# A change to a kernel

A Trainium2 kernel in Tile for eight cores. Each change is traced through the code before it is run; then its result is given, and at the end why.

## The inputs

From the reference program:

~~~python
D_MODEL = 1024
BATCH = 1
SEQ = 1024
DEPTH = 1
EPS = 1e-6
SSM_WIDTH = 512
SSM_GROUP = 16
SSM_GROUPS = SSM_WIDTH // SSM_GROUP
SSM_STATE = 64
DT_MIN = 1e-3
DT_MAX = 1e-1
NSA_HEADS = 8
NSA_KV_HEADS = 2
GQA_RATIO = NSA_HEADS // NSA_KV_HEADS
HEAD_DIM = 64
NSA_WIDTH = NSA_HEADS * HEAD_DIM
KV_WIDTH = NSA_KV_HEADS * HEAD_DIM
CMP_LEN = 32
CMP_STRIDE = 16
CMP_HIDDEN = 256
SLC_LEN = 64
N_SEL = 16
N_LOCAL = 2
WINDOW = 512
Q_BLOCK = 128
BIG = 1e4
REL_BUCKETS = 32
REL_MAX_DIST = 128
D_FF = -(-8 * D_MODEL // (3 * 256)) * 256
IN_SIZES = [SSM_WIDTH, NSA_WIDTH] + [KV_WIDTH] * 6 + [3 * NSA_HEADS, 2 * D_MODEL]
IN_COLS = sum(IN_SIZES)
IN_SPLITS = [int(v) for v in np.cumsum(IN_SIZES)[:-1]]
kernel_name = "hybrid_s5_nsa_gated_block"
~~~

The reference program's inputs, by name, type and shape, before any split over the cores:

~~~text
x: bfloat16 [1, 1024, 1024]
norm_mix_g: bfloat16 [1, 1024]
w_in: bfloat16 [1, 1024, 3864]
ssm_a_re: bfloat16 [1, 32, 64]
ssm_a_im: bfloat16 [1, 32, 64]
ssm_log_dt: bfloat16 [1, 32]
ssm_b_re: bfloat16 [1, 32, 64, 16]
ssm_b_im: bfloat16 [1, 32, 64, 16]
ssm_c_re: bfloat16 [1, 32, 16, 64]
ssm_c_im: bfloat16 [1, 32, 16, 64]
ssm_d: bfloat16 [1, 512]
ssm_w_glu: bfloat16 [1, 512, 512]
w_up_ssm: bfloat16 [1, 512, 1024]
cmp_pos_k: bfloat16 [1, 32, 64]
cmp_pos_v: bfloat16 [1, 32, 64]
cmp_w1_k: bfloat16 [1, 2048, 256]
cmp_w2_k: bfloat16 [1, 256, 64]
cmp_w1_v: bfloat16 [1, 2048, 256]
cmp_w2_v: bfloat16 [1, 256, 64]
rel_bias: bfloat16 [32, 8]
w_up_nsa: bfloat16 [1, 512, 1024]
w_out: bfloat16 [1, 1024, 1024]
norm_ffn_g: bfloat16 [1, 1024]
w_ffn_gate: bfloat16 [1, 1024, 2816]
w_ffn_up: bfloat16 [1, 1024, 2816]
w_ffn_down: bfloat16 [1, 2816, 1024]
norm_final_g: bfloat16 [1024]
~~~

## The kernel

This version passes the check below. Parts that the changes do not touch are left out, as marked.

~~~python
import math
import numpy as np
import ml_dtypes
import concourse.bass as bass
from concourse import mybir
BF = mybir.dt.bfloat16
F32 = mybir.dt.float32
AF = mybir.ActivationFunctionType
OP = mybir.AluOpType
AX = mybir.AxisListType
NEG = -1e30
TWO_PI = 2.0 * math.pi
MAGIC = 12582912.0
EPS = 1e-6
GROUPS = [list(range(8))]
SBUF_BYTES = 207 * 1024
S5_BYTES = 52 * 1024
def input_shard_spec():
    a = ("core_a", "core_b", "hbm")
    return {
        "x": (None, a, None),
        "ssm_a_re": (None, a, None),
# ... lines 23 to 33 left out
def _bucket(d):
    n = np.maximum(d, 0)
    nf = np.maximum(n, 1).astype(np.float32)
    large = 16 + (np.log(nf / np.float32(16)) / np.float32(math.log(128 / 16)) * np.float32(16)).astype(np.int32)
    large = np.minimum(large, 31)
    return np.where(n < 16, n, large)
def _onehot(d):
    oh = np.zeros((33, d.size), np.float32)
    b = _bucket(d)
    ok = d >= 0
    oh[b[ok], np.nonzero(ok)[0]] += 1.0
    oh[31, ok] -= 1.0
    oh[32, ~ok] = 1.0
    return oh
def _bf(a):
    return np.ascontiguousarray(a).astype(ml_dtypes.bfloat16)
def kernel(tc, ins, outs):
    nc = tc.nc
    V, S, P, T, D = nc.vector, nc.scalar, nc.gpsimd, nc.tensor, nc.sync
# ... lines 53 to 56 left out
    b_, c_ = ar // 16, ar % 16
# ... lines 58 to 79 left out
    with (
        tc.sbuf_pool(name="all", bufs=1) as kp,
        tc.tile_pool(name="dram", bufs=1, space=bass.MemoryType.DRAM) as dp,
        tc.psum_pool(name="psb", bufs=2) as pb,
        tc.psum_pool(name="pss", bufs=4) as pss,
    ):
        def big(nm):
            return pb.tile([128, 1024], F32, name=nm, tag="big")
        def sm(nm, dt=F32):
            return pss.tile([128, 512 if dt == F32 else 1024], dt, name=nm, tag="sm")
        plan = {"phase": 0.0, "s5": 0.0}
        arenas = {"main": (0, SBUF_BYTES - S5_BYTES, []), "s5": (SBUF_BYTES - S5_BYTES, SBUF_BYTES, [])}
        def room(shape, dt, arena="main"):
            lo_, hi_, tiles = arenas[arena]
            n = int(np.prod(shape[1:])) * (4 if dt == F32 else 2)
            n = (n + 31) // 32 * 32
            at = lo_
            for lo, hi in sorted((o, o + s_) for o, s_, e_ in tiles if e_ >= plan["s5" if arena == "s5" else "phase"]) + [(hi_, hi_)]:
                if lo - at >= n:
                    return at, n
                at = max(at, hi)
            return None, n
        def sb(shape, dt, nm, end=9, arena="main"):
            off, n = room(shape, dt, arena)
            assert off is not None, (nm, n, plan["phase"])
            arenas[arena][2].append((off, n, end))
            return kp.tile(shape, dt, name=nm, offset=off, tag="at_" + nm, bufs=1)
        def phase(p):
            plan["phase"] = p
        x = sb([128, 1024], BF, "x")
        kk = sb([128, 8, 3, 128], BF, "kk")
# ... lines 111 to 113 left out
        hg = sb([128, 8, 64], BF, "hg")
        z = sb([128, 8, 64], BF, "z")
        oall = sb([128, 8, 64], BF, "oall")
        with tc.collective(replica_groups=GROUPS, shared_outs=[t_[:] for t_ in (kk, vv, qq, uq, hg, z, oall)], sems=7) as cc:
            sems = list(cc.sems)
            def exchange(dst, src, **pattern):
                sem = sems.pop(0)
                inc = cc.remote_dma_broadcast_einops(dst, src, remote_sem=sem, **pattern)
                cc.wait_inc(sem, inc, acquire=[dst])
            def a2a(dst, src, pattern):
                exchange(dst, src, rearrange=pattern)
# ... lines 125 to 127 left out
            def bulk(out, in_, depth=2, after=None):
                d_ = D.dma_start(out=out, in_=in_)
                if after is not None:
                    tc.add_manual_dep(d_.ins, after.ins.name, mybir.DependencyInfo(mybir.DependencyClass.Sync, mybir.DependencyReason.DATA), reason="bulk start")
                if len(chain) >= depth:
                    tc.add_manual_dep(d_.ins, chain[-depth].ins.name, mybir.DependencyInfo(mybir.DependencyClass.Sync, mybir.DependencyReason.DATA), reason="bulk chain")
                chain.append(d_)
# ... lines 135 to 150 left out
            CC = sb([64, 256], BF, "CC", 3.9)
# ... lines 152 to 165 left out
            Bx = sb([128, 4, 16], BF, "Bx", 3.9)
            bre = ins["ssm_b_re"][0].rearrange("g p c -> p g c")
            bim = ins["ssm_b_im"][0].rearrange("g p c -> p g c")
            P.dma_start(out=Bs[0:64], in_=bre)
            P.dma_start(out=Bs[64:128], in_=bim)
# ... lines 171 to 173 left out
            V.memset(tab[:], NEG)
            P.dma_start(out=tab[0:32, :], in_=ins["rel_bias"][:, :])
            oht = sb([33, 752], BF, "oht", 0)
            D.dma_start(out=oht[:], in_=d_oh[:, :])
# ... lines 178 to 183 left out
            post = sb([32, 128], BF, "post", 3.9)
            D.dma_start(out=post[:, 0:64], in_=ins["cmp_pos_k"][0])
            D.dma_start(out=post[:, 64:128], in_=ins["cmp_pos_v"][0])
            dvec = sb([128, 4], BF, "dvec", 3.9)
            mhalf = sb([128, 1], F32, "mhalf")
            V.memset(mhalf[:], -0.5)
            warm = sb([128, 1], F32, "warm")
            S.activation(warm[:], mhalf[:], AF.Exp)
            hpi = sb([128, 1], F32, "hpi", 4, arena="s5")
            V.memset(hpi[:], 0.5 * math.pi)
            w2m = sb([128, 8, 192], BF, "w2m", 4)
            P.memset(w2m[:], 0.0)
            vct = sb([128, 2, 64], BF, "vct", 4)
            P.memset(vct[:], 0.0)
            kct = sb([128, 64], BF, "kct", 4)
            P.memset(kct[:], 0.0)
            hx = sb([128, 64], F32, "hx", 1)
            P.memset(hx[:], 0.0)
            fz = sb([128, 128], BF, "fz", 4)
            P.memset(fz[:], 0.0)
            P.memset(fz[32:33, :], NEG)
            Gc = sb([128, 4, 129], BF, "Gc", 4, arena="s5")
            Gs = sb([128, 4, 129], BF, "Gs", 4, arena="s5")
            P.memset(Gc[:, :, 0:1], 0.0)
            P.memset(Gs[:, :, 0:1], 0.0)
            def rstd_of(src, nm, junk):
                ss = sb([128, 1], F32, "ss_" + nm)
                S.activation(junk, src, AF.Square, accum_out=ss[:])
                ms = sb([128, 1], F32, "ms_" + nm)
                V.tensor_scalar(ms[:], ss[:], 1.0 / 1024, EPS, OP.mult, OP.add)
                r = sb([128, 1], F32, "r_" + nm)
                P.tensor_tensor(r[:], ms[:], mhalf[:], OP.pow)
                return r
            wselt = sb([64, 4, 240], BF, "wselt", 4)
            D.dma_start(out=wselt[:], in_=d_w[0:64, :].rearrange("p (g c) -> p g c", g=4))
            w1bd = sb([128, 32, 128], BF, "w1bd", 1)
            P.memset(w1bd[0:64, :, 64:128], 0.0)
            P.memset(w1bd[64:128, :, 0:64], 0.0)
            for t, nm in enumerate(["cmp_w1_k", "cmp_w1_v"]):
                D.dma_start(out=w1bd[64 * t:64 * t + 64, :, 64 * t:64 * t + 64], in_=ins[nm][0].rearrange("(l d) h -> d l h", d=64))
            w2r = sb([128, 4, 64], BF, "w2r", 1)
            for t, nm in enumerate(["cmp_w2_k", "cmp_w2_v"]):
                D.dma_start(out=w2r[64 * t:64 * t + 64], in_=ins[nm][0].rearrange("(r h) d -> h r d", h=64))
            for b in range(8):
                D.dma_start(out=dvec[16 * b:16 * b + 16, :], in_=ins["ssm_d"][0].rearrange("(g c) -> c g", g=4))
            gsel = sb([128, 2], F32, "gsel", 1)
            d_gs = nc.inline_tensor(np.concatenate([np.tile(np.array([[1.0, 0.0]], np.float32), (4 * 128, 1)),
                                                    np.tile(np.array([[0.0, 1.0]], np.float32), (4 * 128, 1))]), name="c_gsel")
            pid = D.partition_id()
            D.dma_start(out=gsel[:], in_=d_gs[bass.ds(pid * 128, 128), :])
            wgu, wdt = {}, {}
            wgr = ins["w_ffn_gate"][0].rearrange("(p k) n -> p k n", k=8)
            wur = ins["w_ffn_up"][0].rearrange("(p k) n -> p k n", k=8)
            wdr = ins["w_ffn_down"][0].rearrange("(m p) n -> p m n", p=128)
            def ffn_tile(shape, nm, end):
                for arena in ("main", "s5"):
                    if (arena == "main" or plan["phase"] > 4) and room(shape, BF, arena)[0] is not None:
                        return sb(shape, BF, nm, end, arena)
                return None
            def ffn_loads():
                for c in range(11):
                    if c not in wgu:
                        t_ = ffn_tile([128, 2, 8, 256], "wgu%d" % c, 6.005 + 0.01 * c)
                        if t_ is None:
                            return
                        wgu[c] = t_
                        bulk(t_[:, 0], wgr[:, :, 256 * c:256 * c + 256])
                        bulk(t_[:, 1], wur[:, :, 256 * c:256 * c + 256])
                for c in range(11):
                    if c not in wdt:
                        t_ = ffn_tile([128, 2, 1024], "wd%d" % c, 6.505 + 0.01 * c)
                        if t_ is None:
                            return
                        wdt[c] = t_
                        bulk(t_[:], wdr[:, 2 * c:2 * c + 2])
            def sf(shape, nm, dt=F32):
                return sb(shape, dt, nm, 4, arena="s5")
            s5v = {}
            def s5_setup():
                are, aim = lam[:, 0:4], lam[:, 4:8]
                sh3 = [128, 4, 16]
                def rnd(dst, src, E=V):
                    k_ = sf(list(dst.shape), "rk%d" % rnd.n)
                    rnd.n += 1
                    E.tensor_scalar(k_[:], src, MAGIC, None, OP.add)
                    E.tensor_scalar(k_[:], k_[:], MAGIC, None, OP.subtract)
                    E.tensor_tensor(dst, src, k_[:], OP.subtract)
# ... lines 271 to 285 left out
                tj = sf([128, 4, 128], "tj")
                P.tensor_tensor(tj[:], f8r[:].unsqueeze(2).to_broadcast([128, 4, 128]), jrow.unsqueeze(1).to_broadcast([128, 4, 128]), OP.mult)
                angj = sf([128, 2, 512], "angj")
                tjf = tj[:].rearrange("p g n -> p (g n)")
                rnd(angj[:, 0], tjf, E=P)
                mg = sf(sh3, "mg")
                V.tensor_tensor(mg[:], xx[:].unsqueeze(2).to_broadcast(sh3), ncst.unsqueeze(1).to_broadcast(sh3), OP.mult)
                S.activation(mg[:], mg[:], AF.Exp)
                tn = sf(sh3, "tn")
                V.tensor_tensor(tn[:], ft[:].unsqueeze(2).to_broadcast(sh3), ncst.unsqueeze(1).to_broadcast(sh3), OP.mult)
                ang = sf([128, 2, 64], "ang")
                rnd(ang[:, 0], tn[:].rearrange("p g n -> p (g n)"))
                yr = sf([128, 8], "yr")
                rnd(yr[:, 0:4], ft[:])
                V.tensor_scalar(yr[:, 4:8], yr[:, 0:4], 0.5, None, OP.mult)
                yield
                S.activation(ang[:, 1], ang[:, 0], AF.Abs)
                sn = sf([128, 2, 64], "sn")
                s1 = sf([128, 8], "s1")
                S.activation(sn[:, 0], ang[:, 0], AF.Sin, scale=TWO_PI)
                S.activation(sn[:, 1], ang[:, 1], AF.Sin, scale=-TWO_PI, bias=hpi[:])
                S.activation(s1[:], yr[:], AF.Sin, scale=TWO_PI)
                den = sf([128, 4], "den")
                t4 = sf([128, 4], "t4")
                V.tensor_tensor(den[:], are, are, OP.mult)
                V.tensor_tensor(t4[:], aim, aim, OP.mult)
                V.tensor_tensor(den[:], den[:], t4[:], OP.add)
                V.reciprocal(den[:], den[:])
                V.tensor_scalar(Bx[0:64].rearrange("p g c -> p (g c)"), Bx[0:64].rearrange("p g c -> p (g c)"), -1.0, None, OP.mult)
                yield
                R_ = sf(sh3, "R_", BF)
                I_ = sf(sh3, "I_", BF)
                V.tensor_tensor(R_[:], mg[:], sn[:, 1].rearrange("p (g n) -> p g n", g=4), OP.mult)
                V.tensor_tensor(I_[:], mg[:], sn[:, 0].rearrange("p (g n) -> p g n", g=4), OP.mult)
                yield
                cpl = [sf([128, 1024], "cpl%d" % b, BF) for b in range(2)]
                S.activation(angj[:, 1], angj[:, 0], AF.Abs)
                tjs = sf([128, 2, 512], "tjs")
                S.activation(tjs[:, 0], angj[:, 0], AF.Sin, scale=TWO_PI)
                S.activation(tjs[:, 1], angj[:, 1], AF.Sin, scale=-TWO_PI, bias=hpi[:])
                sinT, cosT = tjs[:, 0], tjs[:, 1]
                yield
                def cplx(nm, i0, n, a_, b_2, op):
                    o = sf([128, 4, n, 16], nm, BF)
                    sh = [128, 4, n, 16]
                    u1, u2 = (c_[:, 0:64 * n].rearrange("p (g n c) -> p g n c", g=4, n=n) for c_ in cpl)
                    V.tensor_tensor(u1, R_[:, :, i0:i0 + n].unsqueeze(3).to_broadcast(sh), a_[:].unsqueeze(2).to_broadcast(sh), OP.mult)
                    yield
                    V.tensor_tensor(u2, I_[:, :, i0:i0 + n].unsqueeze(3).to_broadcast(sh), b_2[:].unsqueeze(2).to_broadcast(sh), OP.mult)
                    yield
                    V.tensor_tensor(o[:], u1, u2, op)
                    yield
                    return o
                CB = yield from cplx("CB", 8, 8, Cb, Ca, OP.subtract)
                ex = mg[:, :, 8]
                em1 = sf([128, 4], "em1")
                cm1 = sf([128, 4], "cm1")
                nr = sf([128, 4], "nr")
                ni = sf([128, 4], "ni")
                qr = sf([128, 4], "qr")
                qi = sf([128, 4], "qi")
                t5 = sf([128, 4], "t5")
                V.scalar_tensor_tensor(em1[:], ex, 1.0, th[:], OP.add, OP.mult)
                V.scalar_tensor_tensor(cm1[:], s1[:, 4:8], -2.0, s1[:, 4:8], OP.mult, OP.mult)
                V.tensor_tensor(ni[:], ex, s1[:, 0:4], OP.mult)
                V.scalar_tensor_tensor(nr[:], cm1[:], 1.0, em1[:], OP.add, OP.mult)
                V.tensor_tensor(t4[:], ni[:], aim, OP.mult)
                V.tensor_tensor(nr[:], nr[:], cm1[:], OP.add)
                V.tensor_tensor(qi[:], ni[:], are, OP.mult)
                yield
                V.tensor_tensor(qr[:], nr[:], are, OP.mult)
                V.tensor_tensor(t5[:], nr[:], aim, OP.mult)
                V.tensor_tensor(qr[:], qr[:], t4[:], OP.add)
                V.tensor_tensor(qi[:], qi[:], t5[:], OP.subtract)
                V.tensor_tensor(qr[:], qr[:], den[:], OP.mult)
                V.tensor_tensor(qi[:], qi[:], den[:], OP.mult)
                yield
                qrb = qr[:].unsqueeze(2).to_broadcast(sh3)
                qib = qi[:].unsqueeze(2).to_broadcast(sh3)
                bs = sf(sh3, "bs", BF)
                bx = sf(sh3, "bx", BF)
                tb = [sf(sh3, "tb%d" % b) for b in range(4)]
                V.tensor_tensor(tb[0][:], Bs[:], qrb, OP.mult)
                V.tensor_tensor(tb[2][:], Bx[:], qrb, OP.mult)
                V.tensor_tensor(tb[1][:], Bx[:], qib, OP.mult)
                V.tensor_tensor(tb[3][:], Bs[:], qib, OP.mult)
                V.tensor_tensor(bs[:], tb[0][:], tb[1][:], OP.add)
                V.tensor_tensor(bx[:], tb[2][:], tb[3][:], OP.subtract)
                yield
                PB = yield from cplx("PB", 7, 8, bs, bx, OP.add)
                PBx = yield from cplx("PBx", 7, 8, bx, bs, OP.subtract)
                CA = yield from cplx("CA", 0, 16, Ca, Cb, OP.add)
                psp = sm("ps_pt", BF)
                PT = sf([128, 8, 128], "PT", BF)
                for g in range(4):
                    T.transpose(psp[:, 128 * g:128 * g + 128], PB[:, g].rearrange("p n c -> p (n c)"), ident)
                    T.transpose(psp[:, 512 + 128 * g:512 + 128 * g + 128], PBx[:, g].rearrange("p n c -> p (n c)"), ident)
                S.copy(PT[:].rearrange("p a b -> p (a b)"), psp[:])
                yield
                dv32 = sf([128, 4], "dv32")
                V.tensor_copy(dv32[:], dvec[:])
                yield
                dg = sf([128, 4, 128], "dg", BF)
                for g in range(4):
                    V.tensor_scalar(dg[:, g], ident, dv32[:, g:g + 1], None, OP.mult)
                psm = sm("ps_m")
                for g in range(4):
                    o = psm[:, 128 * g:128 * g + 128]
                    T.matmul(o, dg[:, g], adm, start=True, stop=False)
                    T.matmul(o, PB[:, g].rearrange("p n c -> p (n c)"), CA[:, g, 0:8].rearrange("p n c -> p (n c)"), start=False, stop=True)
                MT = sf([128, 4, 128], "MT", BF)
                V.tensor_tensor(MT[:], psm[:].rearrange("p (g m) -> p g m", g=4), mask.unsqueeze(1).to_broadcast([128, 4, 128]), OP.mult)
                yield
                rho = sf([128, 4, 128], "rho")
                S.copy(rho[:], mg[:, :, 15:16].to_broadcast([128, 4, 128]))
                V.memset(rho[:, :, 0:1], 0.0)
                yield
                s5v.update(PT=PT, MT=MT, rho=rho, CA=CA, CB=CB, cosT=cosT, sinT=sinT)
            def s5_run():
                PT, MT, rho, CA, CB, cosT, sinT = (s5v[n] for n in ("PT", "MT", "rho", "CA", "CB", "cosT", "sinT"))
                uqf = uq[:].rearrange("p r t -> p (r t)")
                uqs = uqf.rearrange("p (j s) -> p s j", s=8)
# ... lines 408 to 412 left out
                U = sf([128, 4, 128], "U", BF)
# ... lines 414 to 426 left out
                G = sf([128, 512], "G")
# ... lines 428 to 453 left out
            def s5_all():
                yield from s5_setup()
                yield from s5_run()
            fill = s5_all()
            def step(n):
                for _ in range(n):
                    if next(fill, "end") == "end":
                        return
            xn = sb([128, 1024], BF, "xn")
            xv = x[:].rearrange("t (p k) -> t k p", k=8)
            gmb = gmix[:].unsqueeze(2).to_broadcast([128, 8, 128])
            psx = sm("ps_xT", BF)
            psv = psx[:].rearrange("p (k t) -> p k t", k=8)
# ... lines 467 to 477 left out
            for hh in range(2):
                sl = slice(4 * hh, 4 * hh + 4)
                V.tensor_tensor(hlo[:, sl], prod[:, sl], hhi[:, sl], OP.subtract)
            ms1 = sb([128, 1], F32, "ms1")
            V.tensor_scalar(ms1[:], ss1[:], 1.0 / 1024, EPS, OP.mult, OP.add)
            r1 = sb([128, 1], F32, "r1")
            P.tensor_tensor(r1[:], ms1[:], mhalf[:], OP.pow)
# ... lines 485 to 488 left out
            T.transpose(psa[:, 64:128], CC[:, 0:128], ident[0:64, 0:64])
            T.transpose(psa[:, 128:192], CC[:, 128:256], ident[0:64, 0:64])
            lam = sb([128, 8], F32, "lam", 4, arena="s5")
            V.tensor_copy(lam[:], psa[:, 0:8])
            Ca = sb([128, 4, 16], BF, "Ca", 4, arena="s5")
            Cb = sb([128, 4, 16], BF, "Cb", 4, arena="s5")
            V.tensor_copy(Ca[:].rearrange("p g c -> p (g c)"), psa[:, 64:128])
            V.tensor_scalar(Ca[64:128].rearrange("p g c -> p (g c)"), psa[64:128, 64:128], -1.0, None, OP.mult)
            V.tensor_scalar(Cb[:].rearrange("p g c -> p (g c)"), psa[:, 128:192], -1.0, None, OP.mult)
            step(3)
            pkv1 = sm("ps_kv1")
            pkv2 = sm("ps_kv2")
            for k in range(8):
                T.matmul(pkv1[:, 0:512], hhi[:, k], wkv[:, k, 0:512], start=(k == 0), stop=False, skip_group_check=True)
                T.matmul(pkv2[:, 0:280], hhi[:, k], wkv[:, k, 512:792], start=(k == 0), stop=False, skip_group_check=True)
                T.matmul(pkv1[:, 256:384], hlo[:, k], wkv[:, k, 256:384], start=False, stop=(k == 7), skip_group_check=True)
                T.matmul(pkv2[:, 0:128], hlo[:, k], wkv[:, k, 512:640], start=False, stop=(k == 7), skip_group_check=True)
            psr = big("ps_tab")
            T.matmul(psr[0:1, 0:368], tab[:], oht[:, 0:368], start=True, stop=True)
            T.matmul(psr[0:1, 512:896], tab[:], oht[:, 368:752], start=True, stop=True)
            kx = [sb([128, 2, 128], BF, "kx%d" % t, 0) for t in range(3)]
            for t, pp, o_ in ((0, pkv1, 256), (1, pkv2, 0)):
                src = pp[:, o_:o_ + 128].rearrange("p (g c) -> p g c", g=2)
                V.tensor_scalar(kx[t][:, :, 0:64], src, r1[:], None, OP.mult)
                V.scalar_tensor_tensor(kx[t][:, :, 64:128], src, r1[:], kx[t][:, :, 0:64], OP.mult, OP.subtract)
            S.activation(kx[2][:].rearrange("p g (t c) -> p t g c", t=2), pkv1[:, 0:256].rearrange("p (t g c) -> p t g c", t=2, g=2), AF.Copy, scale=r1[:])
            rows = sb([1, 752], BF, "rows", 0)
            S.copy(rows[:, 0:368], psr[0:1, 0:368])
            S.copy(rows[:, 368:752], psr[0:1, 512:896])
            drow = dp.tile([1, 752], BF, name="drow")
# ... lines 519 to 524 left out
            def q_mm(ks):
                for k in ks:
                    for hl in range(2):
                        T.matmul(pq[:], (hhi, hlo)[hl][:, k], wq[:, k], start=(hl == 0 and k == 0), stop=(hl == 1 and k == 7))
# ... lines 529 to 540 left out
            for t, pp, o_ in ((0, pkv1, 384), (1, pkv2, 128)):
                src = pp[:, o_:o_ + 128].rearrange("p (g c) -> p g c", g=2).unsqueeze(2).to_broadcast([128, 2, 4, 64])
                dst = vsend[:, :, 64 * t:64 * t + 64].rearrange("p (g r) c -> p g r c", g=2)
                if t == 0:
                    V.tensor_scalar(dst, src, r1[:], None, OP.mult)
                else:
                    S.activation(dst, src, AF.Copy, scale=r1[:])
            V.tensor_scalar(vsend[:, :, 128:131], pkv2[:, 256:280].rearrange("p (s c) -> p s c", s=8), r1[:], None, OP.mult)
            a2a(vv[:], vsend[:], "R p S f -> S p R f")
# ... lines 550 to 552 left out
            V.tensor_scalar(qx[:, :, 0], pqv, r8[:], None, OP.mult)
            V.scalar_tensor_tensor(qx[:, :, 1], pqv, r8[:], qx[:, :, 0], OP.mult, OP.subtract)
            psq = sm("ps_qt", BF)
            for h in range(8):
# ... lines 557 to 563 left out
            for k in range(8):
                T.matmul(pu[:], hhi[:, k], wu_[:, k], start=(k == 0), stop=(k == 7))
            step(2)
            ux = sb([128, 512], BF, "ux", 0)
            V.tensor_scalar(ux[:], pu[:], r1[:], None, OP.mult)
            psut = sm("ps_ut", BF)
            for h in range(8):
                T.transpose(psut[0:64, 128 * h:128 * h + 128], ux[:, 64 * h:64 * h + 64], ident)
            usend = sb([64, 8, 128], BF, "usend", 0)
            psutv = psut[0:64, :].rearrange("p (s t) -> p s t", s=8)
            V.tensor_copy(usend[:, 0:4], psutv[:, 0:4])
            u_last = S.copy(usend[:, 4:8], psutv[:, 4:8])
            a2a(uq[:], usend[:], "R p S f -> S p R f")
            wbr = []
            for t in range(4):
                t_ = sb([128, 8, 512], BF, "wbr%d" % t, 4)
                for h in range(2):
                    bulk(t_[:, 4 * h:4 * h + 4], wr[:, 4 * h:4 * h + 4, 1816 + 512 * t:1816 + 512 * t + 512], after=u_last if t == 0 else None)
                wbr.append(t_)
            psp_ = sm("ps_pos", BF)
            T.transpose(psp_[:, 0:32], post[:], ident[0:32, 0:32])
            posT = sb([128, 32], BF, "posT", 1)
            V.tensor_copy(posT[:], psp_[:, 0:32])
            phase(1)
            psh = sm("ps_hb")
            for l in range(32):
                T.matmul(psh[:, 0:1], w1bd[:, l], posT[:, l:l + 1], start=(l == 0), stop=(l == 31))
            hb = sb([128, 1], F32, "hb", 1)
            V.tensor_copy(hb[:], psh[:, 0:1])
            psc = sm("ps_c")
            for l in range(32):
                T.matmul(psc[:, 64 * (l // 16):64 * (l // 16) + 64], w1bd[:, l], kk[:, :, 2, l % 16:128:16], start=(l % 16 == 0), stop=(l % 16 == 15))
            hx1 = sb([128, 64], F32, "hx1", 1)
            S.activation(hx1[:], psc[:, 0:64], AF.Identity, bias=hb[:])
            V.tensor_tensor(hx[:, 0:63], psc[:, 65:128], hx1[:, 0:63], OP.add)
            hy = sb([128, 64], F32, "hy", 1)
            V.tensor_tensor(hy[:], hx[:], hx[:], OP.mult)
            V.tensor_scalar(hy[:], hy[:], 0.044715, 1.0, OP.mult, OP.add)
            V.tensor_tensor(hy[:], hy[:], hx[:], OP.mult)
            S.activation(hy[:], hy[:], AF.Tanh, scale=math.sqrt(2.0 / math.pi))
            V.tensor_scalar(hx[:], hx[:], 0.5, None, OP.mult)
            hs = sb([128, 64], BF, "hs", 1)
            V.scalar_tensor_tensor(hs[:], hy[:], 1.0, hx[:], OP.add, OP.mult)
            exchange(hg[:], hs[:], repeat="R p f -> S p R f")
            for g in range(2):
                S.activation(w2m[0:64, 4 * g:4 * g + 4, 0:64], w2r[0:64], AF.Copy, scale=gsel[0:64, g:g + 1])
                S.activation(w2m[0:64, 4 * g:4 * g + 4, 64:128], w2r[0:64], AF.Copy, scale=gsel[0:64, g:g + 1])
                S.activation(w2m[64:128, 4 * g:4 * g + 4, 128:192], w2r[64:128], AF.Copy, scale=gsel[64:128, g:g + 1])
            phase(2)
            wglu = sb([128, 4, 512], BF, "wglu", 5)
            bulk(wglu[:], ins["ssm_w_glu"][0].rearrange("(k p) n -> p k n", p=128))
            wus = sb([128, 4, 1024], BF, "wus", 5)
            wun = sb([128, 4, 1024], BF, "wun", 5)
            wout = sb([128, 8, 1024], BF, "wout", 5)
            for t_, nm, n in ((wus, "w_up_ssm", 4), (wun, "w_up_nsa", 4), (wout, "w_out", 8)):
                v_ = ins[nm][0].rearrange("(k p) n -> p k n", p=128)
                for k in range(0, n, 2):
                    bulk(t_[:, k:k + 2], v_[:, k:k + 2])
            r05 = sb([128, 1], F32, "r05")
            V.tensor_scalar(r05[:], r1[:], 0.5, None, OP.mult)
            gT = sb([128, 4, 512], BF, "gT", 5)
            def branch_gate(qd):
                pg = sm("pg")
                for k in range(8):
                    T.matmul(pg[:], hhi[:, k], wbr[qd][:, k], start=(k == 0), stop=(k == 7))
                S.activation(gT[:, qd], pg[:], AF.Tanh, scale=r05[:])
            qsw = sb([128, 8, 128], BF, "qsw", 4)
            V.tensor_copy(qsw[0:64], qq[64:128])
            V.tensor_copy(qsw[64:128], qq[0:64])
            gat = sb([128, 8, 3], F32, "gat", 4)
            S.activation(gat[:, :, 2:3], vv[:, :, 128:129], AF.Tanh, scale=0.5)
            S.activation(gat[:, :, 0:2], vv[:, :, 129:131], AF.Tanh, scale=0.5)
            V.tensor_scalar(gat[:], gat[:], 0.5, 0.5, OP.mult, OP.add)
            osend = sb([128, 8, 64], BF, "osend", 4)
            sums = sb([128, 8, 3], F32, "sums", 4)
            mx = sb([128, 8, 3], F32, "mx", 4)
            obuf = sb([128, 8, 192], F32, "obuf", 4)
            eP = [sb([128, 1024], BF, "eP%d" % b, 4) for b in range(3)]
            pTs = [sb([128, 1024], BF, "pTs%d" % b, 4) for b in range(3)]
            eC = sb([128, 8, 64], BF, "eC", 4)
            pCT = sb([128, 4, 128], BF, "pCT", 4)
            st = {}
            def scores(ps, i, t, j0):
                for b0 in range(j0, i + 1, 4):
                    b1 = min(b0 + 4, i + 1)
                    o = ps[:, 128 * (b0 - j0):128 * (b1 - j0)]
                    mms = [(o, qq[:, i], kk[:, b0:b1, t]), (o, qsw[:, i], kk[:, b0:b1, t])]
                    for j in range(b0, b1):
                        oj = ps[:, 128 * (j - j0):128 * (j - j0) + 128]
                        if j == i - 1 and j + 1 < b1:
                            mms.append((ps[:, 128 * (j - j0):128 * (j - j0) + 256], jmat, hk[:, 0:256]))
                        elif j == i - 1:
                            mms.append((oj, jmat, hk[:, 0:128]))
                        elif j == i and j == b0:
                            mms.append((oj, jmat, hk[:, 128:256]))
                        if t == 1 and i - j == 4:
                            mms.append((oj, jmat, h4))
                    for e, (o_, a, b) in enumerate(mms):
                        T.matmul(o_, a, b, start=(e == 0), stop=(e == len(mms) - 1), skip_group_check=True)
            def stage1(u, i, t):
                j0 = 0 if t == 0 else max(0, i - 4)
                n = i + 1 - j0
                ps = big("pS")
                scores(ps, i, t, j0)
                V.tensor_reduce(mx[:, i, t:t + 1], ps[:, 0:128 * n], axis=AX.X, op=OP.max, negate=True)
                st[u] = (ps, j0, n)
            def exps(u, i, t):
                ps, j0, n = st[u]
                S.activation(eP[u % 3][:, 0:128 * n], ps[:, 0:128 * n], AF.Exp, bias=mx[:, i, t:t + 1], accum_out=sums[:, i, t:t + 1])
            def flip(u, i, t):
                ps, j0, n = st[u]
                pt = sm("pT", BF)
                for e in range(n):
                    T.transpose(pt[:, 128 * e:128 * e + 128], eP[u % 3][:, 128 * e:128 * e + 128], ident)
                (S.copy if t == 0 else V.tensor_copy)(pTs[u % 3][:, 0:128 * n], pt[:, 0:128 * n])
            def pv(u, i, t):
                ps, j0, n = st.pop(u)
                if t == 0:
                    st[i, "o"] = sm("pO")
                pO = st[i, "o"]
                for e in range(n):
                    T.matmul(pO[:, 64 * t:64 * t + 64], pTs[u % 3][:, 128 * e:128 * e + 128], vv[:, j0 + e, 64 * t:64 * t + 64], start=(e == 0), stop=(e == n - 1))
                if t == 1:
                    S.copy(obuf[:, i, 0:128], pO[:, 0:128])
            def combine(i0):
                sl = sums[:, i0:i0 + 4]
                V.tensor_scalar(sl, sl, 1e-30, None, OP.max)
                V.reciprocal(sl, sl)
                V.tensor_tensor(sl, sl, gat[:, i0:i0 + 4], OP.mult)
                ob = obuf[:, i0:i0 + 4].rearrange("p i (t c) -> p i t c", t=3)
                V.tensor_tensor(ob, ob, sl.unsqueeze(3).to_broadcast([128, 4, 3, 64]), OP.mult)
                V.tensor_tensor(ob[:, :, 0], ob[:, :, 0], ob[:, :, 1], OP.add)
                V.tensor_tensor(osend[:, i0:i0 + 4], ob[:, :, 0], ob[:, :, 2], OP.add)
            def cmp_branch():
                hgd = sb([128, 8, 2, 64], BF, "hgd", 4)
                V.tensor_copy(hgd[:], hg[:].unsqueeze(2).to_broadcast([128, 8, 2, 64]))
                psk2 = sm("ps_kc")
                for r in range(8):
                    T.matmul(psk2[:, 0:64], w2m[:, r, 0:128], hg[:, r], start=(r == 0), stop=(r == 7))
                for r in range(8):
                    T.matmul(psk2[:, 64:128], hgd[:, r].rearrange("p a n -> p (a n)"), w2m[:, r, 128:192], start=(r == 0), stop=(r == 7))
                kch = sb([128, 64], BF, "kch", 4)
                V.tensor_copy(kch[:, 0:63], psk2[:, 0:63])
                V.tensor_copy(kct[0:64, 0:63], kch[0:64, 0:63])
                V.tensor_tensor(kct[64:128, 0:63], psk2[64:128, 0:63], kch[64:128, 0:63], OP.subtract)
                V.tensor_copy(vct[0:64, 0], psk2[0:64, 64:128])
                V.tensor_copy(vct[64:128, 1], psk2[64:128, 64:128])
                yield
                pc = sm("pC")
                for i in range(8):
                    o = pc[:, 64 * i:64 * i + 64]
                    T.matmul(o, qq[:, i], kct[:], start=True, stop=False)
                    T.matmul(o, qsw[:, i], kct[:], start=False, stop=False)
                    T.matmul(o, fz[:], selc[:, 56 - 8 * i:120 - 8 * i], start=False, stop=True)
                V.tensor_reduce(mx[:, :, 2], pc[:].rearrange("p (i n) -> p i n", i=8), axis=AX.X, op=OP.max, negate=True)
                V.tensor_scalar(mx[:, :, 2], mx[:, :, 2], 1e20, None, OP.min)
                for i in range(8):
                    S.activation(eC[:, i], pc[:, 64 * i:64 * i + 64], AF.Exp, bias=mx[:, i, 2:3], accum_out=sums[:, i, 2:3])
                yield
                ptc = sm("pTc", BF)
                for i in range(4):
                    T.transpose(ptc[:, 128 * i:128 * i + 128], eC[:, 2 * i:2 * i + 2].rearrange("p a n -> p (a n)"), ident)
                V.tensor_copy(pCT[:].rearrange("p a n -> p (a n)"), ptc[:, 0:512])
                yield
                poc = sm("pOc")
                for i in range(8):
                    T.matmul(poc[:, 64 * i:64 * i + 64], pCT[:, i // 2], vct[:, i % 2], start=True, stop=True)
                S.copy(obuf[:, :, 128:192], poc[:].rearrange("p (i c) -> p i c", i=8))
                yield
            units = [(i, t) for i in range(7, -1, -1) for t in range(2)]
            cmpb = cmp_branch()
            nu = len(units)
            for u in range(nu + 2):
                if u < nu:
                    stage1(u, *units[u])
                if 0 <= u - 1 < nu:
                    flip(u - 1, *units[u - 1])
                if u < nu:
                    exps(u, *units[u])
                if u >= 2:
                    pv(u - 2, *units[u - 2])
                step(2 if u < 8 else 1)
                if u in (5, 7, 9, 11):
                    next(cmpb, None)
                if u in (11, 13, 15, 17):
                    branch_gate((u - 11) // 2)
                if u == 12:
                    combine(4)
            combine(0)
            step(1000)
            a2a(oall[:], osend[:], "R p S f -> S p R f")
            order.__exit__(None, None, None)
            ffn_loads()
        phase(5)
        def tok_t(src, nm):
            p_ = sm("pt_" + nm, BF)
            o = sb([128, 4, 128], BF, nm, 9)
            for k in range(4):
                T.transpose(p_[:, 128 * k:128 * k + 128], src[:, 128 * k:128 * k + 128], ident)
            V.tensor_copy(o[:].rearrange("p k t -> p (k t)"), p_[:, 0:512])
            return o
        zT = tok_t(z[:].rearrange("p r f -> p (r f)"), "zT")
        pgl = sm("pgl")
        for m in range(4):
            for k in range(4):
                T.matmul(pgl[:, 128 * m:128 * m + 128], wglu[:, k, 128 * m:128 * m + 128], zT[:, k], start=(k == 0), stop=(k == 3))
        gl = sb([128, 512], BF, "gl", 9)
        S.activation(gl[:], pgl[:], AF.Tanh, scale=0.5)
        z2 = sb([128, 4, 128], BF, "z2", 9)
        V.scalar_tensor_tensor(z2[:].rearrange("p k t -> p (k t)"), gl[:], 1.0, zT[:].rearrange("p k t -> p (k t)"), OP.add, OP.mult)
        oT = tok_t(oall[:].rearrange("p r f -> p (r f)"), "oT")
        ta = sb([128, 2, 512], F32, "ta", 9)
        tb_ = sb([128, 2, 512], F32, "tb_", 9)
        tt = sb([128, 2, 512], BF, "tt", 9)
        for n in range(2):
            pa = sm("pa")
            for k in range(4):
                T.matmul(pa[:], z2[:, k], wus[:, k, 512 * n:512 * n + 512], start=(k == 0), stop=(k == 3))
            V.scalar_tensor_tensor(ta[:, n], gT[:, n], 1.0, pa[:], OP.add, OP.mult)
        tT = sb([128, 8, 128], BF, "tT", 9)
        for n in range(2):
            pn = sm("pn")
            for k in range(4):
                T.matmul(pn[:], oT[:, k], wun[:, k, 512 * n:512 * n + 512], start=(k == 0), stop=(k == 3))
            V.scalar_tensor_tensor(tb_[:, n], gT[:, 2 + n], 1.0, pn[:], OP.add, OP.mult)
            V.scalar_tensor_tensor(tt[:, n], ta[:, n], 0.5, tb_[:, n], OP.mult, OP.add)
            ptt = sm("ptt", BF)
# ... lines 791 to 829 left out
                tg = sb([128, 256], F32, "tg%d" % c, plan["phase"])
                S.activation(tg[:], pf[:, 0:256], AF.Tanh, scale=0.5)
                t2 = sb([128, 256], F32, "t2%d" % c, plan["phase"])
# ... lines 833 to 855 left out
~~~

## The check

Each version is built for the chip and then run in the instruction-level simulator with its race detector on. The run must end, and the outputs must be finite and agree with the reference within bounds. A version can fail by a data race, a semaphore race, a deadlock, NaN or inf, wrong values, a read of memory that it has not written, or a refusal by the build. The simulator fills memory that was never written with NaN and refuses most reads of bytes that still belong to an earlier tile. Tile gives a tile its slot at its first write; tiles of one tag take their slots in the order in which the code first writes them, while other ready work may be reordered; a deadlock over slots is found when the kernel is built.

## Change 1, to the kernel above

~~~diff
--- before.py
+++ after.py
@@ -197,7 +197,7 @@
             P.memset(vct[:], 0.0)
             kct = sb([128, 64], BF, "kct", 4)
             P.memset(kct[:], 0.0)
-            hx = sb([128, 64], F32, "hx", 1)
+            hx = sb([128, 64], F32, "hx", 4)
             P.memset(hx[:], 0.0)
             fz = sb([128, 128], BF, "fz", 4)
             P.memset(fz[:], 0.0)
@@ -216,17 +216,17 @@
                 return r
             wselt = sb([64, 4, 240], BF, "wselt", 4)
             D.dma_start(out=wselt[:], in_=d_w[0:64, :].rearrange("p (g c) -> p g c", g=4))
-            w1bd = sb([128, 32, 128], BF, "w1bd", 1)
+            w1bd = sb([128, 32, 128], BF, "w1bd", 2)
             P.memset(w1bd[0:64, :, 64:128], 0.0)
             P.memset(w1bd[64:128, :, 0:64], 0.0)
             for t, nm in enumerate(["cmp_w1_k", "cmp_w1_v"]):
                 D.dma_start(out=w1bd[64 * t:64 * t + 64, :, 64 * t:64 * t + 64], in_=ins[nm][0].rearrange("(l d) h -> d l h", d=64))
-            w2r = sb([128, 4, 64], BF, "w2r", 1)
+            w2r = sb([128, 4, 64], BF, "w2r", 4)
             for t, nm in enumerate(["cmp_w2_k", "cmp_w2_v"]):
                 D.dma_start(out=w2r[64 * t:64 * t + 64], in_=ins[nm][0].rearrange("(r h) d -> h r d", h=64))
             for b in range(8):
                 D.dma_start(out=dvec[16 * b:16 * b + 16, :], in_=ins["ssm_d"][0].rearrange("(g c) -> c g", g=4))
-            gsel = sb([128, 2], F32, "gsel", 1)
+            gsel = sb([128, 2], F32, "gsel", 4)
             d_gs = nc.inline_tensor(np.concatenate([np.tile(np.array([[1.0, 0.0]], np.float32), (4 * 128, 1)),
                                                     np.tile(np.array([[0.0, 1.0]], np.float32), (4 * 128, 1))]), name="c_gsel")
             pid = D.partition_id()
@@ -318,25 +318,25 @@
                 V.tensor_tensor(R_[:], mg[:], sn[:, 1].rearrange("p (g n) -> p g n", g=4), OP.mult)
                 V.tensor_tensor(I_[:], mg[:], sn[:, 0].rearrange("p (g n) -> p g n", g=4), OP.mult)
                 yield
-                cpl = [sf([128, 1024], "cpl%d" % b, BF) for b in range(2)]
                 S.activation(angj[:, 1], angj[:, 0], AF.Abs)
                 tjs = sf([128, 2, 512], "tjs")
                 S.activation(tjs[:, 0], angj[:, 0], AF.Sin, scale=TWO_PI)
                 S.activation(tjs[:, 1], angj[:, 1], AF.Sin, scale=-TWO_PI, bias=hpi[:])
                 sinT, cosT = tjs[:, 0], tjs[:, 1]
                 yield
-                def cplx(nm, i0, n, a_, b_2, op):
+                cpl = {E: [sf([128, 1024 if E is P else 512], "cpl%d%d" % (n, b), BF) for b in range(2)] for n, E in enumerate((V, P))}
+                def cplx(nm, i0, n, a_, b_2, op, E):
                     o = sf([128, 4, n, 16], nm, BF)
                     sh = [128, 4, n, 16]
-                    u1, u2 = (c_[:, 0:64 * n].rearrange("p (g n c) -> p g n c", g=4, n=n) for c_ in cpl)
-                    V.tensor_tensor(u1, R_[:, :, i0:i0 + n].unsqueeze(3).to_broadcast(sh), a_[:].unsqueeze(2).to_broadcast(sh), OP.mult)
-                    yield
-                    V.tensor_tensor(u2, I_[:, :, i0:i0 + n].unsqueeze(3).to_broadcast(sh), b_2[:].unsqueeze(2).to_broadcast(sh), OP.mult)
-                    yield
-                    V.tensor_tensor(o[:], u1, u2, op)
-                    yield
+                    u1, u2 = (c_[:, 0:64 * n].rearrange("p (g n c) -> p g n c", g=4, n=n) for c_ in cpl[E])
+                    E.tensor_tensor(u1, R_[:, :, i0:i0 + n].unsqueeze(3).to_broadcast(sh), a_[:].unsqueeze(2).to_broadcast(sh), OP.mult)
+                    E.tensor_tensor(u2, I_[:, :, i0:i0 + n].unsqueeze(3).to_broadcast(sh), b_2[:].unsqueeze(2).to_broadcast(sh), OP.mult)
+                    E.tensor_tensor(o[:], u1, u2, op)
                     return o
-                CB = yield from cplx("CB", 8, 8, Cb, Ca, OP.subtract)
+                CB = cplx("CB", 8, 8, Cb, Ca, OP.subtract, P)
+                yield
+                CA = cplx("CA", 0, 16, Ca, Cb, OP.add, P)
+                yield
                 ex = mg[:, :, 8]
                 em1 = sf([128, 4], "em1")
                 cm1 = sf([128, 4], "cm1")
@@ -372,9 +372,9 @@
                 V.tensor_tensor(bs[:], tb[0][:], tb[1][:], OP.add)
                 V.tensor_tensor(bx[:], tb[2][:], tb[3][:], OP.subtract)
                 yield
-                PB = yield from cplx("PB", 7, 8, bs, bx, OP.add)
-                PBx = yield from cplx("PBx", 7, 8, bx, bs, OP.subtract)
-                CA = yield from cplx("CA", 0, 16, Ca, Cb, OP.add)
+                PBx = cplx("PBx", 7, 8, bx, bs, OP.subtract, P)
+                PB = cplx("PB", 7, 8, bs, bx, OP.add, V)
+                yield
                 psp = sm("ps_pt", BF)
                 PT = sf([128, 8, 128], "PT", BF)
                 for g in range(4):
@@ -495,7 +495,7 @@
             V.tensor_copy(Ca[:].rearrange("p g c -> p (g c)"), psa[:, 64:128])
             V.tensor_scalar(Ca[64:128].rearrange("p g c -> p (g c)"), psa[64:128, 64:128], -1.0, None, OP.mult)
             V.tensor_scalar(Cb[:].rearrange("p g c -> p (g c)"), psa[:, 128:192], -1.0, None, OP.mult)
-            step(3)
+            step(4)
             pkv1 = sm("ps_kv1")
             pkv2 = sm("ps_kv2")
             for k in range(8):
@@ -574,6 +574,7 @@
             V.tensor_copy(usend[:, 0:4], psutv[:, 0:4])
             u_last = S.copy(usend[:, 4:8], psutv[:, 4:8])
             a2a(uq[:], usend[:], "R p S f -> S p R f")
+            step(1)
             wbr = []
             for t in range(4):
                 t_ = sb([128, 8, 512], BF, "wbr%d" % t, 4)
@@ -582,43 +583,9 @@
                 wbr.append(t_)
             psp_ = sm("ps_pos", BF)
             T.transpose(psp_[:, 0:32], post[:], ident[0:32, 0:32])
-            posT = sb([128, 32], BF, "posT", 1)
+            posT = sb([128, 32], BF, "posT", 2)
             V.tensor_copy(posT[:], psp_[:, 0:32])
             phase(1)
-            psh = sm("ps_hb")
-            for l in range(32):
-                T.matmul(psh[:, 0:1], w1bd[:, l], posT[:, l:l + 1], start=(l == 0), stop=(l == 31))
-            hb = sb([128, 1], F32, "hb", 1)
-            V.tensor_copy(hb[:], psh[:, 0:1])
-            psc = sm("ps_c")
-            for l in range(32):
-                T.matmul(psc[:, 64 * (l // 16):64 * (l // 16) + 64], w1bd[:, l], kk[:, :, 2, l % 16:128:16], start=(l % 16 == 0), stop=(l % 16 == 15))
-            hx1 = sb([128, 64], F32, "hx1", 1)
-            S.activation(hx1[:], psc[:, 0:64], AF.Identity, bias=hb[:])
-            V.tensor_tensor(hx[:, 0:63], psc[:, 65:128], hx1[:, 0:63], OP.add)
-            hy = sb([128, 64], F32, "hy", 1)
-            V.tensor_tensor(hy[:], hx[:], hx[:], OP.mult)
-            V.tensor_scalar(hy[:], hy[:], 0.044715, 1.0, OP.mult, OP.add)
-            V.tensor_tensor(hy[:], hy[:], hx[:], OP.mult)
-            S.activation(hy[:], hy[:], AF.Tanh, scale=math.sqrt(2.0 / math.pi))
-            V.tensor_scalar(hx[:], hx[:], 0.5, None, OP.mult)
-            hs = sb([128, 64], BF, "hs", 1)
-            V.scalar_tensor_tensor(hs[:], hy[:], 1.0, hx[:], OP.add, OP.mult)
-            exchange(hg[:], hs[:], repeat="R p f -> S p R f")
-            for g in range(2):
-                S.activation(w2m[0:64, 4 * g:4 * g + 4, 0:64], w2r[0:64], AF.Copy, scale=gsel[0:64, g:g + 1])
-                S.activation(w2m[0:64, 4 * g:4 * g + 4, 64:128], w2r[0:64], AF.Copy, scale=gsel[0:64, g:g + 1])
-                S.activation(w2m[64:128, 4 * g:4 * g + 4, 128:192], w2r[64:128], AF.Copy, scale=gsel[64:128, g:g + 1])
-            phase(2)
-            wglu = sb([128, 4, 512], BF, "wglu", 5)
-            bulk(wglu[:], ins["ssm_w_glu"][0].rearrange("(k p) n -> p k n", p=128))
-            wus = sb([128, 4, 1024], BF, "wus", 5)
-            wun = sb([128, 4, 1024], BF, "wun", 5)
-            wout = sb([128, 8, 1024], BF, "wout", 5)
-            for t_, nm, n in ((wus, "w_up_ssm", 4), (wun, "w_up_nsa", 4), (wout, "w_out", 8)):
-                v_ = ins[nm][0].rearrange("(k p) n -> p k n", p=128)
-                for k in range(0, n, 2):
-                    bulk(t_[:, k:k + 2], v_[:, k:k + 2])
             r05 = sb([128, 1], F32, "r05")
             V.tensor_scalar(r05[:], r1[:], 0.5, None, OP.mult)
             gT = sb([128, 4, 512], BF, "gT", 5)
@@ -643,6 +610,16 @@
             eC = sb([128, 8, 64], BF, "eC", 4)
             pCT = sb([128, 4, 128], BF, "pCT", 4)
             st = {}
+            phase(2.5)
+            wglu = sb([128, 4, 512], BF, "wglu", 5)
+            bulk(wglu[:], ins["ssm_w_glu"][0].rearrange("(k p) n -> p k n", p=128))
+            wus = sb([128, 4, 1024], BF, "wus", 5)
+            wun = sb([128, 4, 1024], BF, "wun", 5)
+            wout = sb([128, 8, 1024], BF, "wout", 5)
+            for t_, nm, n in ((wus, "w_up_ssm", 4), (wun, "w_up_nsa", 4), (wout, "w_out", 8)):
+                v_ = ins[nm][0].rearrange("(k p) n -> p k n", p=128)
+                for k in range(0, n, 2):
+                    bulk(t_[:, k:k + 2], v_[:, k:k + 2])
             def scores(ps, i, t, j0):
                 for b0 in range(j0, i + 1, 4):
                     b1 = min(b0 + 4, i + 1)
@@ -694,7 +671,38 @@
                 V.tensor_tensor(ob, ob, sl.unsqueeze(3).to_broadcast([128, 4, 3, 64]), OP.mult)
                 V.tensor_tensor(ob[:, :, 0], ob[:, :, 0], ob[:, :, 1], OP.add)
                 V.tensor_tensor(osend[:, i0:i0 + 4], ob[:, :, 0], ob[:, :, 2], OP.add)
+            def compress():
+                psh = sm("ps_hb")
+                for l in range(32):
+                    T.matmul(psh[:, 0:1], w1bd[:, l], posT[:, l:l + 1], start=(l == 0), stop=(l == 31))
+                yield
+                hb = sb([128, 1], F32, "hb", 4)
+                V.tensor_copy(hb[:], psh[:, 0:1])
+                psc = sm("ps_c")
+                for l in range(32):
+                    T.matmul(psc[:, 64 * (l // 16):64 * (l // 16) + 64], w1bd[:, l], kk[:, :, 2, l % 16:128:16], start=(l % 16 == 0), stop=(l % 16 == 15))
+                yield
+                hx1 = sb([128, 64], F32, "hx1", 4)
+                S.activation(hx1[:], psc[:, 0:64], AF.Identity, bias=hb[:])
+                V.tensor_tensor(hx[:, 0:63], psc[:, 65:128], hx1[:, 0:63], OP.add)
+                hy = sb([128, 64], F32, "hy", 4)
+                V.tensor_tensor(hy[:], hx[:], hx[:], OP.mult)
+                V.tensor_scalar(hy[:], hy[:], 0.044715, 1.0, OP.mult, OP.add)
+                V.tensor_tensor(hy[:], hy[:], hx[:], OP.mult)
+                S.activation(hy[:], hy[:], AF.Tanh, scale=math.sqrt(2.0 / math.pi))
+                yield
+                V.tensor_scalar(hx[:], hx[:], 0.5, None, OP.mult)
+                hs = sb([128, 64], BF, "hs", 4)
+                V.scalar_tensor_tensor(hs[:], hy[:], 1.0, hx[:], OP.add, OP.mult)
+                exchange(hg[:], hs[:], repeat="R p f -> S p R f")
+                yield
+                for g in range(2):
+                    S.activation(w2m[0:64, 4 * g:4 * g + 4, 0:64], w2r[0:64], AF.Copy, scale=gsel[0:64, g:g + 1])
+                    S.activation(w2m[0:64, 4 * g:4 * g + 4, 64:128], w2r[0:64], AF.Copy, scale=gsel[0:64, g:g + 1])
+                    S.activation(w2m[64:128, 4 * g:4 * g + 4, 128:192], w2r[64:128], AF.Copy, scale=gsel[64:128, g:g + 1])
+                yield
             def cmp_branch():
+                yield from compress()
                 hgd = sb([128, 8, 2, 64], BF, "hgd", 4)
                 V.tensor_copy(hgd[:], hg[:].unsqueeze(2).to_broadcast([128, 8, 2, 64]))
                 psk2 = sm("ps_kc")
@@ -743,15 +751,17 @@
                 if u >= 2:
                     pv(u - 2, *units[u - 2])
                 step(2 if u < 8 else 1)
-                if u in (5, 7, 9, 11):
+                if u != 6:
                     next(cmpb, None)
-                if u in (11, 13, 15, 17):
-                    branch_gate((u - 11) // 2)
+                if u in (13, 15):
+                    branch_gate((u - 13) // 2)
                 if u == 12:
                     combine(4)
             combine(0)
             step(1000)
             a2a(oall[:], osend[:], "R p S f -> S p R f")
+            branch_gate(2)
+            branch_gate(3)
             order.__exit__(None, None, None)
             ffn_loads()
         phase(5)
~~~

### Trace

1. The diff by hunk.
 - `hx`, `w2r` and `gsel` go from end 1 to end 4; `w1bd` goes from 1 to 2.
 - `cpl` becomes a dict with two buffers per engine: V 512 columns, P 1024 columns. `cplx` takes an engine and loses its yields. CB, CA and PBx run on P, PB on V.
 - `step(3)` becomes `step(4)`, and a `step(1)` follows the `uq` exchange.
 - `posT` gets end 2. The compression block leaves its place and becomes generator `compress()` (tag "sm": `ps_hb`, `ps_c`; one semaphore, popped in `exchange`). Its small tiles get end 4.
 - The `wglu`, `wus`, `wun`, `wout` loads move below `st = {}`, under `phase(2.5)`.
 - `cmp_branch` first runs `compress()`. It advances at every u except 6. Gates 0 and 1 run at u = 13 and 15, gates 2 and 3 after the last `a2a`.

2. `cplx` on P. Operands are `R_`, `I_`, `Ca`, `Cb`, `bs`, `bx`, `cpl`, `o`, all made by `sf` or `sb`, so all in SBUF. The Trainium skill (PSUM page) says GpSimd may not touch PSUM; none of these is PSUM. CA has n = 16, so 64·16 = 1024 columns, the width of P's buffers. CB and PBx have n = 8, 512 columns, within 1024. PB on V needs 512 and has 512. Both dict keys are made by `enumerate((V, P))`, and only V and P are looked up. With the yields gone, `cplx` returns `o` directly, and no call keeps `yield from`.

3. Are the scratch buffers reused safely? On P: CB writes `u1`, `u2`, reads both; CA then rewrites them. These are same-tile accesses that Tile tracks, and GpSimd core k handles partitions 16k to 16k+15 of every instruction, with every operand here at partition 0. V's pair is used once. No unordered access.

4. Does CB read `Ca` and `Cb` before they are written? The generator needs `lam`, made just above, so the printed start is `step(4)`. That line stands after `V.tensor_scalar(Cb[:]...)`. CA reads the same two. `PB` and `PBx` read `bs` and `bx`, written before the preceding yield. `PB` is still bound before `T.transpose(psp..., PB...)`, and CA before `psm`. The names passed to `s5v.update` all exist.

5. Does `s5_run` now start before `uq` is sent? Visible yields of `s5_setup` were 4, then CB 3, two in the quotient, one for `bs`, nine for PB, PBx and CA, then four: 23. Now they are 4, 1, 1, 2, 1, 1, 4: 14. Printed steps before `a2a(uq[:]...)` are 4 + 2 = 6. Lines 519-524, 529-540 and 550-563 are partly left out and may hold steps; eight more would be needed before the run part could be entered. What is printed leaves a margin, though not a proof.

6. Space of the "s5" arena, 53248 bytes. Growth is 2·1024 + 2·2048 − 2·2048 = 2048. Visible setup tiles, including Gc, Gs and cpl, come to about 35.9 KB, and U and G add 3072. The rest sits in left-out lines (s5_setup and s5_run, partly left out), so the total cannot be formed.

7. `compress()` and its lifetimes. While `eP`, `pTs`, `gT` and the others are placed, the phase is 1, so `w1bd` (end 2) is kept. Then `phase(2.5)` runs and `room` keeps only `e_ >= plan[...]`. `w1bd` and `posT`, with end 2, count as free from there. `wglu` (4096 bytes), `wus` and `wun` (8192 each) and `wout` (16384) may be laid over `w1bd` (32·128·2 = 8192 bytes). Their `bulk` writes stand in the code before the first `next(cmpb)`, where `T.matmul(psh..., w1bd[:, l], posT...)` still reads. Does a load destroy the weights, or does it wait for ever?

8. First against destruction. Tile releases a tile after all its accessors, and a tile takes its slot at its first write. So the overlaid load waits until the `psc` matmuls have read `w1bd`. Then against a cycle. The matmuls need `w1bd`, `posT`, `kk` and one "sm" slot; none comes from `wglu`, `wus`, `wun` or `wout`, first used at phase 5. The `bulk` chain leads only from earlier loads to later ones, so a held load holds later loads alone. The D queue may stop there; nothing printed between that point and the `psc` matmuls feeds them from D. The wait resolves if the scheduler lets other ready work pass. The context behind `order.__exit__` is opened in a left-out line; were it to forbid the matmuls to pass a blocked load, this would be a slot deadlock.

9. `hb` has the same shape. It is placed at u = 1 under phase 2.5 and may land on `posT` or `w1bd`. Its copy then waits for `psc`'s matmuls, which do not read `hb`. `psh` occupies one of four "sm" slots meanwhile and `psc` needs one more. At u = 1 the others are the `pT` of unit 0 and at most an S5 tile; neither waits on `hb` by data. `hx1`, `hy` and `hs` are written after `psc` is computed, so after the last read of `w1bd`.

10. The loop by hand.
 - u = 0: `psh`. u = 1: `hb`, `psc`. u = 2: `hx1` to the tanh. u = 3: `hs`, `exchange(hg)`. u = 4: `w2m`. u = 5: `hgd`, `kct`, `vct`. u = 6: none. u = 7: `pC`, `eC`. u = 8: `pCT`. u = 9: `obuf[:, :, 128:192]`. u = 10 onward: `next(cmpb, None)` returns None.
 - `combine(4)` at u = 12 reads `obuf[:, 4:8]` and `sums[..., 2]`, written at u = 9 and 7. The t = 1 unit of i = 4 is unit 7, whose `pv` runs at u = 9. All earlier.
 - `combine(0)` follows u = 17, after `pv(15)`.

11. Values. `hx[:, 63]` keeps the memset zero through the move, and end 4 protects `hx`. `w2r` and `gsel` are read at u = 4 and also have end 4. `psc`'s two groups run one after the other in a bank, so the second `start` clears only bits of a finished group; the Trainium skill (PSUM page) says data stays.

12. Semaphores. `exchange` pops in code order, and seven outputs share seven semaphores. The `hg` pop may now change places with the one for `z` in s5_run (partly left out). Every core emits the same program, so both ends agree, and each semaphore still has one increment source and one wait.

13. Gates. `branch_gate(2)` and `(3)` read `hhi`, `wbr[2]`, `wbr[3]` and `r05`, and stand before `ffn_loads()`, while the phase is 2.5 and `wbr` has end 4. `gT[:, 2 + n]` is read in phase 5. All four columns are written.

14. Main-arena room: the four weights need 36864 bytes, `wout` contiguous. The total depends on left-out tiles.

15. Weighing. Nothing printed gives a certain fault. The riskiest new access is the late read of `w1bd` under weights already placed over it; the release after all accessors closes it, with the matmuls independent of those loads. What remains is a slot deadlock at the build under the unseen `order`, then a shortage of space. The forecast is a pass, with moderate confidence.

Verdict before the run: it passes the check (chance of passing: 62 in 100).

### Result

The version passed the check.

## Why change 1 passed

A near version deadlocked:

~~~text
concourse.bass_interp.DeadlockException: Deadlock detected!
Tile gfin_1267 (needed by I-1268, InstDMACopy from kernel.py::813) is waiting for a slot of tag 'at_gfin' of pool 'all' (bufs=1); live tiles on the bytes of that tag's free slots: pTs1_480, pTs2_481.
Tile hs_723 (needed by I-724, InstTensorScalarPtr from kernel.py::696) is waiting for a slot of tag 'at_hs' of pool 'all' (bufs=1); live tiles on the bytes of that tag's free slots: hy_673.
Tile wgu0_1290 (needed by I-1291, InstDMACopy from kernel.py::129) is waiting for a slot of tag 'at_wgu0' of pool 'all' (bufs=1); live tiles on the bytes of that tag's free slots: wglu_484.
[cut]
~~~

From that version to this one:

~~~diff
--- before.py
+++ after.py
@@ -677,5 +677,5 @@
                     T.matmul(psh[:, 0:1], w1bd[:, l], posT[:, l:l + 1], start=(l == 0), stop=(l == 31))
                 yield
-                hb = sb([128, 1], F32, "hb", 2)
+                hb = sb([128, 1], F32, "hb", 4)
                 V.tensor_copy(hb[:], psh[:, 0:1])
                 psc = sm("ps_c")
@@ -683,8 +683,8 @@
                     T.matmul(psc[:, 64 * (l // 16):64 * (l // 16) + 64], w1bd[:, l], kk[:, :, 2, l % 16:128:16], start=(l % 16 == 0), stop=(l % 16 == 15))
                 yield
-                hx1 = sb([128, 64], F32, "hx1", 2)
+                hx1 = sb([128, 64], F32, "hx1", 4)
                 S.activation(hx1[:], psc[:, 0:64], AF.Identity, bias=hb[:])
                 V.tensor_tensor(hx[:, 0:63], psc[:, 65:128], hx1[:, 0:63], OP.add)
-                hy = sb([128, 64], F32, "hy", 2)
+                hy = sb([128, 64], F32, "hy", 4)
                 V.tensor_tensor(hy[:], hx[:], hx[:], OP.mult)
                 V.tensor_scalar(hy[:], hy[:], 0.044715, 1.0, OP.mult, OP.add)
@@ -693,5 +693,5 @@
                 yield
                 V.tensor_scalar(hx[:], hx[:], 0.5, None, OP.mult)
-                hs = sb([128, 64], BF, "hs", 2)
+                hs = sb([128, 64], BF, "hs", 4)
                 V.scalar_tensor_tensor(hs[:], hy[:], 1.0, hx[:], OP.add, OP.mult)
                 exchange(hg[:], hs[:], repeat="R p f -> S p R f")
~~~

The easiest place to break is `compress()`. Its small tiles are placed after `phase(2.5)`, and `room` counts an arena entry as occupied only if `e_ >= plan[...]`. This rule is in the code. An end of 2 is below 2.5, so such a tile is invisible to `room` as soon as it is placed, and the next small tile may be given the same bytes.

`hs` must not share bytes with `hy`: `V.scalar_tensor_tensor(hs[:], hy[:], 1.0, hx[:], OP.add, OP.mult)` reads `hy` while making the first write of `hs`. On shared bytes that instruction waits for `hy` to be released, and `hy` is released only after that same instruction has read it.

The near version shows this. With both ends at 2, its message says `hs_723` waits for a slot and that the live tile on those bytes is `hy_673`. The waits of `gfin_1267` and `wgu0_1290` are likely consequences. Here `hy = sb([128, 64], F32, "hy", 4)` keeps `hy` counted at phase 2.5, so `hs` gets other bytes.

`w1bd`, still at end 2, may lie under the later weights. That holds because the instructions reading it need none of those weights, so it can be released. In the kernel before the change, the small tiles had end 1 and were placed under `phase(1)`, which still counted them.

On a chip. No chip run of this version is shown, and a pass in the simulator leaves that open.

The trace in hindsight. Nothing tested `hy` against `hs`. Step 1 noted "end 4" and step 9 looked only at older tiles, so the deciding risk stayed open. Step 7 did find the `room` rule.

Step 5, "eight more would be needed": entering `s5_run` takes a fifteenth call, so 15 − 6 = nine on the printed yields. Step 9, "waits for `psc`'s matmuls": true over `w1bd`; printed reads of `posT` end with `psh`. Step 12, "one increment source": `rearrange=` and `repeat=` give every receiver 2 from each of eight senders.

Step 5, step 8's `order`, step 9's "an S5 tile" and step 12's `z` rested on left-out lines or a guess. The pass settles the doubts about room (steps 6, 14) and the slot cycle (steps 8, 9).

To carry over. When allocations move under a later phase in a planner that keeps only tiles with `e_ >= plan[...]`, compare each new tile's end with the phase in force, and check that no tile can share bytes with one that its own first write reads.
